# A change to a kernel

A Trainium2 kernel in Tile. Each change is traced through the code before it is run; then its result is given, and at the end why.

## The inputs

From the reference program:

~~~python
D_MODEL = 1024
BATCH = 1
SEQ = 512
DEPTH = 2
HEAD_DIM = 64
BLOCK = 128
A_HEADS = 8
A_KV = 2
WINDOW = 128
B_HEADS = 8
B_KV = 2
GRID_W = 64
C_WIDTH = 512
C_GROUPS = 4
C_GROUP_DIM = C_WIDTH // C_GROUPS
CHUNK = 128
N_BRANCH = 3
BRANCH_WIDTH = 512
ROPE_THETA = 10000.0
MEM_LEN = 256
X_HEADS = 4
X_HEAD_DIM = 128
X_WIDTH = X_HEADS * X_HEAD_DIM
D_FF = 2816
CONV_W = 3
ALPHA = (2 * DEPTH) ** 0.25
BETA = (8 * DEPTH) ** -0.25
LN_EPS = 1e-5
RMS_EPS = 1e-6
A_Q_W = A_HEADS * HEAD_DIM
A_KV_W = A_KV * HEAD_DIM
B_Q_W = B_HEADS * HEAD_DIM
B_KV_W = B_KV * HEAD_DIM
IN_SIZES = (A_Q_W, A_KV_W, A_KV_W, B_Q_W, B_KV_W, B_KV_W, 2 * C_WIDTH, N_BRANCH * D_MODEL)
D_IN = sum(IN_SIZES)
N_EVEN = (DEPTH + 1) // 2
N_ODD = DEPTH // 2
EPS = 1e-6
A_HEADS_2 = 4
A_WIDTH = D_MODEL // 2
HEAD_DIM_2 = A_WIDTH // A_HEADS_2
IDX_HEADS = 16
IDX_DIM = 64
TOPK_MAX = 256
Q_BLOCK = 128
ROPE_THETA_2 = 500000.0
POOL_WINDOWS = (2, 4, 8, 16)
B_WIDTH = D_MODEL - A_WIDTH
IN_AB = sum(AB_SIZES)
def setup_inputs(seed=0):
    out = dict(first_inputs(seed))
    for name, value in second_inputs(seed + 1).items():
        if name != "x":
            out[name + "_2"] = value
    return out
def setup_inputs(seed=0):
    import zlib
    import numpy as np
    out = dict(_drawn_inputs(seed))
    spreads = {}
    factors = {'b_gate': 3.674,
     'a_sink': 8.0,
     'b_q_gain': 8.0,
     'b_k_gain': 8.0,
     'c_ln_g': 7.98,
     'c_ln_b': 7.997,
     'c_bs': 8.0,
     'f_conv_b': 4.037,
     'norm_cross_2': 8.0,
     'norm_mem_2': 5.796,
     'a_q_norm_2': 8.0,
     'a_k_norm_2': 8.0,
     'conv_b_in_2': 5.536,
     'conv_dw_b_2': 3.269,
     'conv_ln_b_2': 6.31,
     'cross_q_norm_2': 8.0,
     'cross_k_norm_2': 8.0}
    for name, (base, spread) in spreads.items():
        noise = np.random.default_rng([zlib.crc32(name.encode()), seed]).standard_normal(out[name].shape)
        drawn = base * np.exp(spread * noise) if base else spread * noise
        out[name] = __import__('jax').numpy.asarray(drawn.astype(out[name].dtype))
    for name, factor in factors.items():
        out[name] = (out[name] * factor).astype(out[name].dtype)
    return out
~~~

## The kernel

This version passes the check below. Parts that the changes do not touch are left out, as marked.

~~~python
from contextlib import ExitStack, contextmanager
import concourse.bass as bass
import concourse.tile as tile
from concourse import mybir
F32 = mybir.dt.float32
F32R = mybir.dt.float32r
I32 = mybir.dt.int32
AF = mybir.ActivationFunctionType
ALU = mybir.AluOpType
AX = mybir.AxisListType
PSUM = bass.MemoryType.PSUM
S = 512
D = 1024
M = 256
NK = 8
DEPTH = 2
ALPHA = (2 * DEPTH) ** 0.25
FC = 22
NEG = -1e30
PV_SPEC = []
for _l in range(DEPTH):
    PV_SPEC += [(f"bg{_l}", 24), (f"cg{_l}", 4), (f"ln1g{_l}", 8), (f"ln1b{_l}", 8), (f"ln2g{_l}", 8),
                (f"ln2b{_l}", 8), (f"ln3g{_l}", 8), (f"ln3b{_l}", 8), (f"fk{_l}", 132), (f"fb{_l}", 44)]
for _l in range(DEPTH):
    PV_SPEC += [(f"nmix{_l}", 8), (f"ncross{_l}", 8), (f"nmem{_l}", 8), (f"nffn{_l}", 8), (f"xqg{_l}", 2), (f"xkg{_l}", 2)]
PV_SPEC += [("pscale", 4), ("cbin", 16), ("dww", 248), ("dwb", 8), ("clg", 8), ("clb", 8), ("aqg", 1), ("akg", 1)]
PV = {}
NV = 0
for _n, _c in PV_SPEC:
    PV[_n] = NV
    NV += _c
ROWS = {}
NR = 0
for _n, _c in [("cb", 512), ("bs", 512), ("gq", 64), ("gqs", 64), ("gk", 64), ("gks", 64), ("sink", 8)]:
    ROWS[_n] = (NR, _c)
    NR += _c
TAGS = {"o": 8, "p": 8, "q": 8, "m": 8, "r": 6, "w": 6, "v": 4, "t": 4, "f": 3, "c": 3}
HALF = (slice(0, 256), slice(256, 512))
FULL = slice(0, 512)
MEM = ({0: "p", "k": "o", "v": "m", "o": "qp"}, {0: "q", "k": "m", "v": "o", "o": "pq"})
POOLW = 2
LATE = 0
ATH = 2
PARTS = ((0, 8), (8, 16), (16, 22))
class Kernel:
    def __init__(self, ctx, tc, d):
        self.tc, self.nc, self.d = tc, tc.nc, d
        p = lambda name, bufs, **k: ctx.enter_context(tc.tile_pool(name=name, bufs=bufs, **k))
        self.cp = p("const", 1)
        self.rp = p("resid", 1)
        self.xp = p("xhl", 8)
        self.wr = p("wraw", 2)
        self.wh = p("wh", 3)
        self.wl = p("wl", 3)
        self.up = p("univ", 1)
        self.sp = p("small", 12)
        self.dp = p("diag", 1)
        ev, od = (lambda n: tuple(range(0, 2 * n, 2))), (lambda n: tuple(range(1, 2 * n, 2)))
        self.taps = [(ev(n), od(m)) for n, m in ((9, 7),) * 5 + ((11, 8),) * 2 + ((16, 7),)]
        self.ps = p("psum", 1, space=PSUM)
        nc = self.nc
        self.pv = self.cp.tile([128, NV], F32, name="pv")
        self.ident = self.cp.tile([128, 128], F32, name="ident")
        self.mask = self.cp.tile([128, 384], F32, name="mask")
        self.ones1 = self.cp.tile([128, 1], F32, name="ones1")
        nc.vector.memset(self.ones1, 1.0)
        self.o128 = self.cp.tile([128, 128], F32, name="o128")
        nc.vector.memset(self.o128, 1.0 / 128)
        self.mhalf = self.cp.tile([128, 1], F32, name="mhalf")
        nc.vector.memset(self.mhalf, -0.5)
        self.x = [self.rp.tile([128, S], F32, name=f"x{k}", tag=f"x{k}") for k in range(NK)]
        self.final = False
        self.ready = []
        self.ahead = []
        self.marks, self.amarks, self.bmarks = [], [], []
        self.tails = {}
        self.after, self.lmarks, self.held, self.rest = [], [], None, iter(())
        self.side, self.pace, self.turn = iter(()), 0, 0
    def consts(self):
        nc, d = self.nc, self.d
        for t, n in ((self.ident, "ident"), (self.mask, "mask"), (self.pv, "pv")):
            nc.sync.dma_start(t, d[n])
        for n, o, c in (("bg0", 0, 24), ("bg1", 0, 24), ("cbin", 8, 8), ("dww", 0, 248), ("clg", 0, 16)):
            v = self.pv[:, PV[n] + o:PV[n] + o + c]
            nc.vector.tensor_scalar(v, v, 0.5, None, op0=ALU.mult)
    def T(self, tag, dt=F32, shape=None):
        return self.up.tile([128, 512] if shape is None else shape, dt, tag=tag, name=tag, bufs=TAGS[tag])
    def sm(self, n, dt=F32):
        return self.sp.tile([128, n], dt, tag="s", name="s")
    def mm(self):
        return self.ps.tile([128, 512], F32, tag="mm", name="mm", bufs=3)
    def po(self):
        return self.ps.tile([128, 512], F32, tag="o", name="po", bufs=1)
    def pst(self):
        return self.ps.tile([128, 512], F32, tag="t", name="pt", bufs=2)
    def pss(self):
        return self.ps.tile([128, 512], F32, tag="s", name="pss", bufs=2)
    def col(self, n, i):
        c = PV[n] + i
        return self.pv[:, c:c + 1]
    @contextmanager
    def behind(self, *marks):
        with ExitStack() as es:
            for m in marks:
                es.enter_context(self.tc.issue_after(m))
            yield
    def mark(self):
        return self.nc.cur_bb.bb.instructions[-1]
    def mm3(self, out, lh, ll, rh, rl, first, last):
        mm = self.nc.tensor.matmul
        mm(out, lh, rh, start=first, stop=False, skip_group_check=True)
        mm(out, lh, rl, start=False, stop=False, skip_group_check=True)
        mm(out, ll, rh, start=False, stop=last, skip_group_check=True)
    def W(self, ap, kc, tag=None):
        nc = self.nc
        f = ap.shape[-1]
        n = 1 if tag is None else 2
        raw = self.wr.tile([128, f], F32, tag="w", name="wraw")
        nc.sync.dma_start(raw, ap)
        h = [self.wh.tile([128, f], F32R, tag="w", name="wh")] if n == 1 else [self.T(tag, F32R) for _ in range(2)]
        l = [self.wl.tile([128, f], F32R, tag="w", name="wl")] if n == 1 else [self.T(tag, F32R) for _ in range(2)]
        e, w, kp = f // n, f // kc, kc // n
        for i in range(n):
            nc.scalar.copy(h[i][:, :e], raw[:, i * e:(i + 1) * e])
        self.turn += 1
        for i in range(n):
            eng = nc.gpsimd if self.pace and self.turn % POOLW == 0 else nc.vector
            eng.tensor_tensor(l[i][:, :e], raw[:, i * e:(i + 1) * e], h[i][:, :e], op=ALU.subtract)
        for _ in range(self.pace):
            next(self.side, None)
        def at(k):
            s = slice(k % kp * w, (k % kp + 1) * w)
            return h[k // kp][:, s], l[k // kp][:, s]
        return at
    def split(self, role, src, n=512, scale=None):
        h, l = self.T(role, F32R), self.T(role, F32R)
        if scale is not None:
            self.nc.scalar.activation(h[:, :n], src, AF.Copy, scale=scale)
            self.nc.vector.scalar_tensor_tensor(l[:, :n], src, scale, h[:, :n], op0=ALU.mult, op1=ALU.subtract)
            return h, l
        self.nc.scalar.copy(h[:, :n], src)
        self.nc.vector.tensor_sub(l[:, :n], src, h[:, :n])
        return h, l
    def lin(self, units, kc, xs, post, n=512, head=0, tail=0, mid=None, tags=(), spare=False):
# ... lines 145 to 147 left out
        for u, tag in zip(units, tags):
# ... lines 149 to 155 left out
            for j in range(u.shape[-1] // kc // 128):
                c = slice(j * 128, (j + 1) * 128)
                def step(out, k, t, first, part=None, at=at, c=c):
                    h, l = at(k)
                    if part is None:
                        self.mm3(out, h[:, c], l[:, c], xs[k][0][:, t], xs[k][1][:, t], first and k == 0, k == kc - 1)
                    elif part == 0:
                        for w in (h, l):
                            self.nc.tensor.matmul(out, w[:, c], xs[k][0][:, t], start=first and k == 0 and w is h,
                                                  stop=False, skip_group_check=True)
                    else:
                        self.nc.tensor.matmul(out, h[:, c], xs[k][1][:, t], start=False, stop=k == kc - 1,
                                              skip_group_check=True)
                if i < head:
                    early.append((i, step))
                    if i == head - 1:
                        ps = [self.mm() if q else self.po() for q in range(head)]
                        for t in HALF:
                            for part in range(2):
                                for k in range(kc):
                                    marks = self.marks[:part + (part and k >= 4)] if t.start == 0 else []
                                    with self.behind(*marks):
                                        for o, (_, f) in zip(ps, early):
# ... lines 179 to 182 left out
                elif i >= total - tail:
                    late.append((i, step))
                    if len(late) == tail:
                        for t in HALF:
                            for q, (n0, f) in enumerate(late):
                                marks = self.marks[:1 + (q == tail - 1)] if t.start and q else []
                                ps = self.mm()
                                with self.behind(*marks):
# ... lines 191 to 196 left out
                else:
                    ps = self.pss() if spare and head < i <= head + 2 else self.mm()
                    for k in range(kc):
                        step(ps[:, :n], k, slice(0, n), True)
                    post(i, ps, FULL)
                i += 1
    def tok(self, units, xs, post, tiles=4, w=256):
        kc = NK // len(units)
        ps = [self.mm() for _ in range(tiles // 2)]
        for ui, u in enumerate(units):
            at = self.ready.pop(0) if self.ready else self.W(u, kc)
            for t in range(tiles):
                for kk in range(kc):
                    k = ui * kc + kk
                    a, b = (z[:, t * 128:(t + 1) * 128] for z in xs[k])
                    o = ps[t // 2][:, (t % 2) * w:(t % 2 + 1) * w]
                    self.mm3(o, a, b, *at(kk), k == 0 and t % 2 == 0, k == NK - 1)
        for p in range(tiles // 2):
            post(p, ps[p][:, :2 * w].rearrange("p (t c) -> p t c", t=2))
    def tok_head(self, items, xs):
        for p in range(2):
            ps = [self.mm() for _ in items]
            for part in range(2):
                if p == 0 and part:
                    next(self.rest, None)
                for k in range(NK):
                    m = [] if p else self.marks if part and k >= 5 else self.lmarks[:(part or k >= 2) + (part or k >= 5)]
                    with self.behind(*m):
                        for o, (at, _, w) in zip(ps, items):
                            h, l = at(k)
                            if o is ps[0]:
                                for b in (h, l)[:2 - part]:
                                    self.nc.tensor.matmul(o[:w, :256], b, xs[k][part][:, HALF[p]], skip_group_check=True,
                                                          start=k == 0 and b is h and part == 0, stop=part == 1 and k == NK - 1)
                                continue
                            for t in range(2):
                                x = xs[k][part][:, (2 * p + t) * 128:(2 * p + t + 1) * 128]
                                for b in (h, l)[:2 - part]:
                                    self.nc.tensor.matmul(o[:, t * w:(t + 1) * w], x, b, skip_group_check=True,
                                                          start=k == 0 and t == 0 and b is h and part == 0,
                                                          stop=part == 1 and k == NK - 1)
            for o, (_, post, w) in zip(ps, items):
                post(p, o[:w, :256] if o is ps[0] else o[:, :2 * w].rearrange("p (t c) -> p t c", t=2))
# ... lines 240 to 243 left out
    def rstd(self, v, n):
        t = self.sm(n)
        if n <= 8:
            e = self.nc.gpsimd
            y = self.sm(n)
            e.tensor_tensor(y, v, self.mhalf.to_broadcast([128, n]), op=ALU.pow)
# ... lines 250 to 258 left out
        for _ in range(3):
# ... lines 260 to 263 left out
    def colsum(self, out, src, n=512, first=True, last=True):
        for i in range(n // 128):
            self.nc.tensor.matmul(out[:, i:i + 1], src[:, i * 128:(i + 1) * 128], self.ones1,
                                  start=first and i == 0, stop=last, skip_group_check=True)
        return self.mark()
    def bcast(self, out, v):
        for i in range(v.shape[-1]):
            self.nc.tensor.matmul(out[:, i * 128:(i + 1) * 128], v[:, i:i + 1].to_broadcast([128, 128]), self.ident,
                                  start=True, stop=True)
        return self.mark()
    def ln_new(self, eng=None):
        return {"c": None, "d": None, "q": None, "e": eng or self.nc.vector}
    def sq_add(self, st, src, c, first=False):
        nc = self.nc
        if st["q"] is None:
            st["q"], first = self.T("f"), True
        if first:
            nc.scalar.activation(st["q"][:, c], src[:, c], AF.Square)
            return
        sq = self.T("f")
        nc.scalar.activation(sq[:, c], src[:, c], AF.Square)
        nc.vector.tensor_add(st["q"][:, c], st["q"][:, c], sq[:, c])
    def squares(self, st, c):
        sq = {}
        def square(k):
            sq[k] = self.T("r")
            self.nc.scalar.activation(sq[k][:, c], self.x[k][:, c], AF.Square)
        def add(k):
            if k == 0:
                st["q"] = sq[0]
            else:
                self.nc.vector.tensor_add(st["q"][:, c], st["q"][:, c], sq[k][:, c])
        return [square, add]
    def ln_chunk(self, st, xs, m, c):
        nc = self.nc
        self.sq_add(st, xs[m], c, m == 0)
        if m == 1:
            if st["d"] is None:
                st["d"] = self.T("c")
            nc.vector.tensor_add(st["d"][:, c], xs[0][:, c], xs[1][:, c])
        elif m > 1:
            st["e"].tensor_tensor(st["d"][:, c], st["d"][:, c], xs[m][:, c], op=ALU.add)
    def ln_pilot(self, st, x, c):
        ps = self.pst()
        n = x.shape[-1]
        self.nc.tensor.matmul(ps[:, :n], self.o128, x, start=True, stop=True)
        if st["c"] is None:
            st["c"] = self.T("c")
        self.nc.scalar.copy(st["c"][:, c], ps[:, :n])
    def ln_stats(self, st, c, eps):
        nc = self.nc
        g = nc.gpsimd
        ps = self.pst()
        self.colsum(ps[:, 0:2], st["d"][:, c], 256)
        cm = self.colsum(ps[:, 2:4], st["q"][:, c], 256, first=False)
        mv = self.sm(4)
        nc.scalar.activation(mv, ps[:, 0:4], AF.Copy, scale=1.0 / D)
        m, v = mv[:, 0:2], mv[:, 2:4]
        t = self.sm(2)
        g.tensor_tensor(t, m, m, op=ALU.mult)
        g.tensor_tensor(v, v, t, op=ALU.subtract)
        g.tensor_scalar(v, v, eps, None, op0=ALU.add)
        y = self.rstd(v, 2)
        mr = self.sm(2)
        g.tensor_tensor(mr, m, y, op=ALU.mult)
        self.taken = [self.mark()]
        bc = self.pss()
        self.bcast(bc, y)
        self.marks = self.lmarks = [cm, self.bcast(bc[:, 256:], mr)]
        return bc
    def pipe(self, n, stages, strict=True):
        for step in range(n + len(stages) - 1):
            for j in reversed(range(len(stages))):
                if 0 <= step - j < n:
                    with self.behind(*(self.tails.values() if strict else [])):
                        stages[j](step - j)
                    m = self.mark()
                    self.tails[m.engine] = m
    def ln_apply(self, bc, xs, g, b, c, post, own=2):
# ... lines 343 to 347 left out
        def scale(k):
            nc.vector.tensor_tensor(x(k), x(k), bc[:, :256], op=ALU.mult)
            marks[:] = [self.mark()]
        def centre(k):
            if k % own == own - 1:
                nc.gpsimd.tensor_tensor(x(k), x(k), mb[:, :256], op=ALU.subtract)
            else:
                nc.vector.tensor_sub(x(k), x(k), bc[:, 256:])
        def affine(k):
            if own == 1 and k % 2:
                nc.gpsimd.tensor_scalar(x(k), x(k), self.col(g, k), self.col(b, k), op0=ALU.mult, op1=ALU.add)
            else:
                nc.scalar.activation(x(k), x(k), AF.Identity, bias=self.col(b, k), scale=self.col(g, k))
                marks[1:] = [self.mark()]
# ... lines 362 to 366 left out
    def xpair(self):
        return tuple(self.xp.tile([128, S], F32R, tag=t, name=t) for t in ("xh", "xl"))
    def xsplit(self, out, src, c):
        def high(k):
            if k >= len(out):
                out.append(self.xpair())
            self.nc.scalar.copy(out[k][0][:, c], src(k))
        def low(k):
            self.nc.vector.tensor_sub(out[k][1][:, c], src(k), out[k][0][:, c])
        return [high, low]
    def rms_stats(self, st, c):
        nc = self.nc
        ps = self.pst()
        with self.behind(*self.after):
            cm = self.colsum(ps[:, 0:2], st["q"][:, c], 256)
        v = self.sm(2)
        nc.scalar.activation(v, ps[:, 0:2], AF.Copy, scale=1.0 / D, bias=1e-6)
        self.taken = [self.mark()]
        rs = self.pss()
        self.marks = [cm, self.bcast(rs, self.rstd(v, 2))]
        return rs
    def rms_apply(self, rs, g, c, out):
        t = {}
        def scale(k):
            t[k] = self.T("w")[:, c]
            self.nc.vector.scalar_tensor_tensor(t[k], self.x[k][:, c], self.col(g, k), rs[:, :256], op0=ALU.mult, op1=ALU.mult)
            if c.start:
                self.bmarks = [self.mark()]
            else:
                self.amarks = [self.mark()]
        self.pipe(NK, [scale] + self.xsplit(out, lambda k: t[k], c))
    def last(self, units, kc, xs, resid, norm, tail=4, head=0, tags=()):
# ... lines 399 to 402 left out
        def hold():
            next(ga)
            self.held = [] if tail == NK else None
        def first():
            next(ga)
            self.summed = self.mark()
        def release():
            with self.behind(self.summed):
                for f in self.held:
                    f()
            self.held = None
            list(ga)
        mid = {0: hold, 3: first, 7: release} if tail == NK else {0: hold}
        self.lin(units, kc, xs, resid, head=head, tail=tail, mid=mid, tags=tags)
        for i, a in enumerate(self.ahead):
            with self.behind(*(self.taken if tail == NK and i else [])):
                self.ready.append(self.W(*a))
        if tail == NK:
            next(gb)
            next(gb)
            self.rest = gb
        else:
            self.finish(ga, gb)
    def finish(self, *gens):
        gens = list(gens)
        while gens:
            gens = [g for g in gens if next(g, None) is not None]
    def resid_ln(self, st):
        nc, pre, adds = self.nc, {}, {}
        def post(n, ps, c):
# ... lines 433 to 438 left out
            if n not in pre or not whole:
                pre[n] = 1
                f = FULL if whole else c
                with self.behind(*[adds[m] for m in (n - 2,) if whole and m in adds]):
                    nc.vector.scalar_tensor_tensor(self.x[n][:, f], self.x[n][:, f], ALPHA, st["c"][:, f], op0=ALU.mult,
                                                   op1=ALU.subtract)
# ... lines 445 to 470 left out
        def norm(c):
            st2 = {"q": None}
            bc = self.ln_stats(st, c, 1e-5)
            yield 1
            if nxt is None:
                self.ln_apply(bc, self.x, g, b, c, self.xsplit(out, lambda k: self.x[k][:, c], c))
                return
            self.ln_apply(bc, self.x, g, b, c, self.squares(st2, c))
            yield 2
            rs = self.rms_stats(st2, c)
            yield 3
            self.rms_apply(rs, nxt, c, out)
# ... lines 483 to 488 left out
            def conv(c, ps):
                a = self.T("w")
                nc.scalar.activation(a, ps, AF.Identity, bias=self.col(f"fb{l}", c), scale=self.col(f"fk{l}", 44 + c))
                nc.vector.scalar_tensor_tensor(a[:, 1:], ps[:, :S - 1], self.col(f"fk{l}", c), a[:, 1:],
                                               op0=ALU.mult, op1=ALU.add)
                nc.vector.scalar_tensor_tensor(a[:, :S - 1], ps[:, 1:], self.col(f"fk{l}", 88 + c), a[:, :S - 1],
                                               op0=ALU.mult, op1=ALU.add)
                return a
            def post(i, ps, _):
                c = c0 + i // 2
                if i % 2 == 0:
                    a = conv(c, ps)
                    nc.scalar.activation(a, a, AF.Gelu)
                    pend.append(a)
                else:
                    b = conv(FC + c, ps)
                    a = pend.pop()
                    nc.vector.tensor_tensor(b, a, b, op=ALU.mult)
                    hid.append(self.split("op"[len(hid) // 4], b))
# ... lines 508 to 515 left out
    def to_fm(self, role, srcs, ps=None, scale=None):
        ps = ps or self.pst()
        for i, a in enumerate(srcs):
            self.nc.tensor.transpose(ps[:, i * 128:(i + 1) * 128], a, self.ident)
        n = 128 * len(srcs)
        return self.split(role, ps[:, :n], n, scale)
# ... lines 522 to 525 left out
        def tb(o, c0, c1):
            a = tab[:, o + 2 * p * dh:o + (2 * p + 2) * dh].rearrange("p (t c) -> p t c", t=2)[:, :, c0:c1]
            return a[:, :, None, :].to_broadcast([128, 2, nh, c1 - c0])
# ... lines 529 to 539 left out
    def rope_part(self, x, tab, p, nh, dh, rot):
        g = self.nc.gpsimd
        xv = x.rearrange("p t (h c) -> p t h c", h=nh)
        half = rot // 2
        w = 4 * rot
        def tb(o, c0, c1):
            a = tab[:, o + 2 * p * rot:o + (2 * p + 2) * rot].rearrange("p (t c) -> p t c", t=2)[:, :, c0:c1]
            return a[:, :, None, :].to_broadcast([128, 2, nh, c1 - c0])
# ... lines 548 to 555 left out
    def pt_av(self, out, pap, nkt, qr, vap, first=True, last=True, keep=None):
        nc = self.nc
        for kt in range(nkt):
# ... lines 559 to 570 left out
            self.mm3(out[:, q0 * 128:q1 * 128], vh, vl, h[:, :n], l[:, :n], first and kt == 0, last and kt == nkt - 1)
    def wt(self, l, g):
        return [self.d[f"wt{l}"][g, i] for i in range(2)]
    def heads_ab(self, l, br, xs, tabs, mid=None):
# ... lines 575 to 579 left out
        def sumsq(ps, nh, o):
            n = 2 * nh * 64
            sq = self.T("v")
            sqv = sq[:, :n].rearrange("p (t c) -> p t c", t=2)
            nc.scalar.activation(sqv, ps, AF.Square)
            nc.vector.reduce_sum(ss[:, o:o + 2 * nh], sq[:, :n].rearrange("p (h c) -> p h c", c=64), axis=AX.X)
        for u in range(2):
            def post(p, ps, u=u):
                qt[u, p] = self.T("w", shape=[128, 2, 256])
                if isb:
                    sumsq(ps, 4, (u * 2 + p) * 8)
                    self.rope(ps, qt[u, p], tabs[0], p, 4, 64, 2, 16)
                else:
                    self.rope(ps, qt[u, p], tabs, p, 4, 64, 1, 32)
# ... lines 594 to 624 left out
        Q = [self.to_fm("q", [qt[c // 2, t // 2][:, t % 2, (c % 2) * 128:(c % 2 + 1) * 128] for t in range(4)]) for c in range(4)]
        Kt = self.to_fm("r", [kt[t // 2][:, t % 2, :] for t in range(4)])
        return Q, Kt, V, rs
    def attn_a(self, qkv, sink):
        nc = self.nc
        Q, (kh, kl), V, _ = qkv
# ... lines 631 to 633 left out
        for c in range(4):
            o = self.po()
            for half in range(2):
                hd = c + 4 * half
                r = slice(64 * half, 64 * half + 64)
                P = []
# ... lines 640 to 662 left out
                def pap(qt, kt):
                    o0 = (kt - max(0, qt - 1)) * 128
                    return P[qt][:, o0:o0 + 128]
# ... lines 666 to 669 left out
    def attn_b(self, qkv):
# ... lines 671 to 673 left out
        for c in range(4):
            o = self.po()
            for half in range(2):
                r = slice(64 * half, 64 * half + 64)
                P = []
# ... lines 679 to 698 left out
    def gating(self, l, xs, cb, bs, oc):
        nc, d = self.nc, self.d
        ug = []
        def pu(n, ps, _):
            t = self.T("m")
            nc.scalar.activation(t, ps, AF.Gelu)
            ug.append(t)
# ... lines 706 to 708 left out
            def pv(p, ps, u=u):
                t = self.T("v", shape=[128, 2, 256])
                nc.scalar.activation(t, ps, AF.Gelu)
                vt[u, p] = t
                for i in range(2):
                    nc.vector.bn_stats(st[2 * p + i][:, 6 * u:6 * u + 6], t[:, i])
# ... lines 715 to 739 left out
        E = self.T("f")
# ... lines 741 to 778 left out
    def mix(self, l, xs):
# ... lines 780 to 783 left out
        sink = self.cp.tile([128, 8], F32, tag="sink", name="sink")
# ... lines 785 to 788 left out
        g = self.gating(l, xs, cb, bs, oc)
        next(g)
        qkv = self.heads_ab(l, "a", xs, ta, lambda: next(g))
        oa = self.attn_a(qkv, sink)
        mrg = {}
# ... lines 794 to 809 left out
        for k in range(NK):
            h, lo = self.xpair()
            nc.scalar.activation(h, mrg[k], AF.Copy, scale=0.5)
            nc.vector.scalar_tensor_tensor(lo, mrg[k], 0.5, h, op0=ALU.mult, op1=ALU.subtract)
            ms.append((h, lo))
# ... lines 815 to 819 left out
    def split2(self, role, src, eng=None):
        h, lo = self.T(role, F32R, [128, 2, M]), self.T(role, F32R, [128, 2, M])
        self.nc.scalar.copy(h, src)
        a = self.mark()
        (eng or self.nc.vector).tensor_tensor(lo, src, h, op=ALU.subtract)
        self.smarks = a, self.mark()
        return h, lo
    def mem_split(self, role, name, rs=None, gain=None, tmp="f", eng=None):
        out = []
        for q in range(4):
            t = self.T(tmp, shape=[128, 2, M])
            self.nc.sync.dma_start(t, self.d[name][:, 2 * q:2 * q + 2])
            if rs is not None:
                for i in range(2):
                    if eng:
                        self.nc.scalar.activation(t[:, i], t[:, i], AF.Copy, scale=self.col(gain, 2 * q + i))
                        eng.tensor_tensor(t[:, i], t[:, i], rs, op=ALU.mult)
                    else:
# ... lines 838 to 845 left out
        def pk(i, ps, _):
            if i % 2 == 0:
                cur[:] = [self.T("r", F32R, [128, 2, M]), self.T("r", F32R, [128, 2, M])]
            h, lo = (c[:, i % 2] for c in cur)
            self.nc.scalar.copy(h, ps[:, :M])
            self.nc.vector.tensor_sub(lo, ps[:, :M], h)
            K.append((h, lo))
# ... lines 853 to 856 left out
    def softmax_pairs(self, smm, bias, escale):
        nc = self.nc
        P = []
# ... lines 860 to 875 left out
    def x1(self, l, xs):
        nc, d = self.nc, self.d
        K, V = self.kv1(l)
# ... lines 879 to 881 left out
        Q = [(self.T("m", F32R), self.T("m", F32R)) for _ in range(4)]
        O = [(self.T("p", F32R), self.T("p", F32R)) for _ in range(4)]
        sc = 1.0 / float(128) ** 0.5
        def part(out, src, c):
            nc.scalar.copy(out[0][:, c], src)
            a = self.mark()
            nc.vector.tensor_sub(out[1][:, c], src, out[0][:, c])
            self.pmarks = a, self.mark()
        def pe(f):
            f()
# ... lines 892 to 894 left out
            def f():
                for t in range(2):
                    s = slice((2 * p + t) * 128, (2 * p + t + 1) * 128)
                    self.mm3(ps[:, t * M:(t + 1) * M], Q[h][0][:, s], Q[h][1][:, s], K[h][0], K[h][1], t == 0, True)
# ... lines 899 to 910 left out
        def turn(u):
            tp, pt = self.pst(), P[u]
            def f():
                for kt in range(2):
                    for t in range(2):
                        nc.tensor.transpose(tp[:, kt * M + t * 128:kt * M + (t + 1) * 128], pt[:, t, kt * 128:(kt + 1) * 128],
                                            self.ident)
            pe(f)
            P[u] = self.split("t", tp)
        def weigh(u):
            p, h = divmod(u, 4)
            o, (th, tl) = self.po(), P[u]
            def f():
                c = slice((h % 2) * 128, (h % 2 + 1) * 128)
                for kt in range(2):
                    v, k = V[h // 2], slice(kt * M, (kt + 1) * M)
                    self.mm3(o[:, :M], v[0][:, kt, c], v[1][:, kt, c], th[:, k], tl[:, k], kt == 0, kt == 1)
            pe(f)
            part(O[h], o[:, :M], HALF[p])
        def query(i):
            o = self.mm()
            def f():
                for k in range(NK):
                    h, lo = wq[i](k)
                    self.mm3(o[:, :256], h, lo, xs[k][0][:, HALF[1]], xs[k][1][:, HALF[1]], k == 0, k == NK - 1)
            pe(f)
            part(Q[i], o[:, :256], HALF[1])
            done[i] = self.pmarks
        def proj(n, c=HALF[0]):
            o = self.mm()
            def f():
                j = slice((n % 2) * 128, (n % 2 + 1) * 128)
                for k in range(4):
                    h, lo = wo[n // 2](k)
                    self.mm3(o[:, :256], h[:, j], lo[:, j], O[k][0][:, c], O[k][1][:, c], k == 0, k == 3)
            pe(f)
            post(n, o[:, :256], c)
        P = {}
# ... lines 949 to 955 left out
        done = {-1: self.pmarks}
        st, out = self.ln_new(nc.gpsimd), []
        post = self.resid_ln(st)
        self.amarks = self.bmarks = []
# ... lines 960 to 969 left out
        ga, gb = norm(HALF[0]), norm(HALF[1])
        next(ga)
        for n in range(8):
            proj(n, HALF[1])
# ... lines 974 to 976 left out
    def resid_rms(self, st):
        def post(n, ps, c):
            x = self.x[n][:, c]
            self.nc.vector.tensor_add(x, x, ps)
            if st is not None:
                self.sq_add(st, self.x[n], c)
            elif self.final:
                self.nc.sync.dma_start(self.d["out"][:, n], self.x[n])
        return post
    def end2(self, units, kc, xs, nxt, tags, head=0):
        if nxt is None:
            self.final = True
            self.last(units, kc, xs, self.resid_rms(None), None)
            return None
        st, out = {"q": None}, []
        def norm(c):
            rs = self.rms_stats(st, c)
            yield 1
            self.rms_apply(rs, nxt, c, out)
        self.last(units, kc, xs, self.resid_rms(st), norm, head=head, tags=tags)
        return out
    def ab_first(self):
        d = self.d
        return [(d["wab"][6, 0], 4, "p"), (d["wik"][0], NK, None), (d["wab"][6, 1], 4, None), (d["wab"][7, 0], 4, None),
                (d["wab"][7, 1], 4, "m")]
    def ab(self, xs, nxt):
# ... lines 1003 to 1009 left out
        iw = self.cp.tile([128, 64], F32, tag="iw", name="iw")
        ikt = []
        def pik(p, fm):
# ... lines 1013 to 1015 left out
            for i in range(2):
                nc.tensor.transpose(ps[:, i * 80:(i + 1) * 80], f[:80, i * 128:(i + 1) * 128], self.ident[:80, :80])
            ps = ps[:, :160].rearrange("p (t c) -> p t c", t=2)
            nc.scalar.copy(t[:, :, 0:64], ps[:, :, 0:64])
# ... lines 1020 to 1028 left out
        def iq(u):
            def piq(p, ps):
                t = self.T("w", shape=[128, 2, 256])
                nc.scalar.copy(t, ps)
                self.rope_part(t, ti, p, 4, 64, 16)
                it[u].append(t)
            return piq
# ... lines 1036 to 1067 left out
            def post(p, ps):
                t = self.T("q", shape=[128, 2, 256])
                i = (o // 2) * 16 + (u * 2 + p) * 4
                for j in range(4):
                    c = slice((j % 2) * 128, (j % 2 + 1) * 128)
                    nc.scalar.activation(t[:, j // 2, c], ps[:, j // 2, c], AF.Square, accum_out=ss[:, i + j:i + j + 1])
                nc.scalar.copy(t, ps)
                self.taken = [self.mark()]
                self.rope_part(t, rt[o // 2], p, 2, 128, 32)
                tok[w, u, p] = t
            tok2(o + u, post)
        for u in range(4):
            if u > 1:
                tok2(6 + u, iq(u))
            for c in range(2):
                Q = self.to_fm("op"[u // 2], [it[u][t // 2][:, t % 2, c * 128:(c + 1) * 128] for t in range(4)])
                if u == 3 and c:
                    qk("q", 0)
                with self.behind(*(self.taken if u == 3 and c else [])):
                    for h in range(4 * u + 2 * c, 4 * u + 2 * c + 2):
                        for qt in range(1, 4):
                            score(h, qt, Q)
        def topk():
            for qt in range(1, 4):
                n, acc = (qt + 1) * 128, sel[qt]
                for _ in range(16):
                    m8 = self.sm(8)
                    nc.vector.max(m8, acc[:, :n])
                    nc.vector.match_replace(acc[:, :n], m8, acc[:, :n], -3e38)
                    yield
                nc.vector.tensor_scalar(acc[:, :n], acc[:, :n], -2e38, NEG, op0=ALU.is_ge, op1=ALU.mult)
# ... lines 1099 to 1103 left out
        def pu(g, ps, _):
# ... lines 1105 to 1107 left out
            for j in range(g + 1):
                s = 1 << j
                nx = self.T("r" if j == g else "v")
                nc.gpsimd.tensor_tensor(nx[:, s:], cur[:, s:], cur[:, :S - s], op=ALU.add)
                nc.gpsimd.tensor_copy(nx[:, :s], cur[:, :s])
                cur = nx
            w = 2 << g
# ... lines 1115 to 1123 left out
            def pv(p, ps, u=u):
                V[u, p] = self.split2("m", ps)
                vm.append(self.smarks)
# ... lines 1127 to 1130 left out
        rq = self.cp.tile([128, 16], F32, tag="rq", name="rq")
        nc.vector.tensor_scalar(rq, rs[:, 0:16], 128 ** -0.5, None, op0=ALU.mult)
        for u in range(2):
            for p in range(2):
                t, i = tok["k", u, p], 16 + (u * 2 + p) * 4
                for j in range(4):
                    c = slice((j % 2) * 128, (j % 2 + 1) * 128)
                    nc.scalar.activation(t[:, j // 2, c], t[:, j // 2, c], AF.Copy, scale=rs[:, i + j:i + j + 1])
        self.kvs = self.kv2_steps(0)
        for _ in range(2):
            next(self.kvs)
        for _ in self.side:
            pass
        self.pace = 0
        pw = self.W(d["poolw"], 4)
        O = []
        for g in range(4):
# ... lines 1148 to 1151 left out
            t = self.T("v")
            nc.scalar.activation(t, ps, AF.Copy, scale=self.col("pscale", g))
            h, lo = self.xpair()
            nc.scalar.copy(h, t)
            nc.vector.tensor_sub(lo, t, h)
            O.append((h, lo))
        A = []
        def front(h):
# ... lines 1160 to 1163 left out
            P = []
# ... lines 1165 to 1183 left out
        def back(h, P):
            o = self.po()
            c = slice((h % 2) * 128, (h % 2 + 1) * 128)
            self.pt_av(o, lambda qt, kt: P[qt][:, kt * 128:(kt + 1) * 128], 4, lambda kt: (kt, 4),
                       lambda kt: tuple(a[:, kt % 2, c] for a in V[h // 2, kt // 2]))
            oh, ol = self.xpair()
            nc.scalar.copy(oh, o)
            nc.vector.tensor_sub(ol, o, oh)
            A.append((oh, ol))
        P = [front(0)]
        for h in range(4):
            if h < 3:
                P.append(front(h + 1))
            if h < 4:
                next(self.kvs)
            back(h, P[h])
        O = A + O
        return self.end2([d["woab"][u] for u in range(8)], NK, O, nxt, "qqNN")
    def conv(self, xs, nxt):
        nc, d = self.nc, self.d
        hs, st = [], self.ln_new()
        pend = []
        wt = self.T("c", F32R)
        taps = self.pv[:, PV["dww"]:PV["dww"] + 248]
        nc.scalar.copy(wt[:, 0:248], taps)
        nc.vector.tensor_sub(wt[:, 256:504], taps, wt[:, 0:248])
        wt = wt.bitcast(F32)
        def post(i, ps, _):
            c = i // 2
            PE, PL = self.taps[c]
            if i % 2 == 0:
                a = self.T("w")
                nc.scalar.activation(a, ps, AF.Identity, bias=self.col("cbin", c))
                pend.append(a)
                return
            a = pend.pop()
            t = self.T("w")
            nc.scalar.activation(t, ps, AF.Tanh, scale=0.5, bias=self.col("cbin", 8 + c))
            nc.vector.scalar_tensor_tensor(a, t, 1.0, a, op0=ALU.add, op1=ALU.mult)
            w = lambda s: self.col("dww", (30 - s) * 8 + c)
            ah, al = self.split("t", a)
            acc = self.po() if c % 3 == 2 else self.pss()
            for s in PE:
                o = (30 - s) * 8 + c
                dg = self.dp.tile([128, 256], F32R, tag="dg", name="dg", bufs=3)
                for j in range(2):
                    nc.scalar.activation(dg[:, j * 128:(j + 1) * 128], self.ident, AF.Copy,
                                         scale=wt[:, 256 * j + o:256 * j + o + 1])
                self.mm3(acc[:, s:], dg[:, 0:128], dg[:, 128:256], ah[:, :S - s], al[:, :S - s], s == 0, s == PE[-1])
            pa = None
            for s in PL:
                p = self.T("v")
                nc.scalar.activation(p[:, s:], a[:, :S - s], AF.Copy, scale=w(s))
                if pa is None:
                    pa = p
                else:
                    nc.gpsimd.tensor_tensor(pa[:, s:], pa[:, s:], p[:, s:], op=ALU.add)
            h, own = self.T("p"), None
            for s in range(31):
                if s in PE or s in PL:
                    continue
                if c < NK - 1:
                    nc.vector.scalar_tensor_tensor(acc[:, s:], a[:, :S - s], w(s), acc[:, s:], op0=ALU.mult, op1=ALU.add)
                elif own is None:
                    own = self.T("w"), s
                    nc.vector.tensor_scalar(own[0][:, s:], a[:, :S - s], w(s), None, op0=ALU.mult)
                else:
                    nc.vector.scalar_tensor_tensor(own[0][:, s:], a[:, :S - s], w(s), own[0][:, s:], op0=ALU.mult, op1=ALU.add)
            s = PL[0]
            nc.vector.scalar_tensor_tensor(h[:, s:], acc[:, s:], self.col("dwb", c), pa[:, s:], op0=ALU.add, op1=ALU.add)
            if s:
                nc.vector.tensor_scalar(h[:, :s], acc[:, :s], self.col("dwb", c), None, op0=ALU.add)
            if own:
                s = own[1]
                nc.vector.tensor_add(h[:, s:], h[:, s:], own[0][:, s:])
            hs.append(h)
            if c == 0:
                self.ln_pilot(st, h, FULL)
            nc.vector.tensor_sub(h, h, st["c"])
            self.ln_chunk(st, hs, c, FULL)
            if c >= 4:
                next(kv, None)
        self.mem = self.mem_scaled(1)
        kv = self.kvs = self.kv2_steps(1)
        self.lin([d["cwin"][u] for u in range(16)], NK, xs, post, head=3)
        out = []
        def silu(c):
            t = {}
            def tanh(k):
                t[k] = self.T("w")[:, c]
                nc.scalar.activation(t[k], hs[k][:, c], AF.Tanh)
            def gate(k):
                nc.vector.scalar_tensor_tensor(t[k], t[k], 1.0, hs[k][:, c], op0=ALU.add, op1=ALU.mult)
            return [tanh, gate] + self.xsplit(out, lambda k: t[k], c)
        bc = [self.ln_stats(st, c, 1e-6) for c in HALF]
        for _ in kv:
            pass
        units = [d["cwout"][u] for u in range(8)]
        self.ready = [self.W(u, NK, t) for u, t in zip(units, ("t", "v", None, None))]
        with self.behind(*self.taken):
            for c, b in zip(HALF, bc):
                self.ln_apply(b, hs, "clg", "clb", c, silu(c), 1)
        return self.end2(units, NK, out, nxt, "qqNN", head=3)
    def mem_stats(self):
        st = {"q": None}
        for q in range(4):
            t = self.T("m", shape=[128, 2, M])
            self.nc.sync.dma_start(t, self.d["mem2T"][:, 2 * q:2 * q + 2])
            for i in range(2):
                self.sq_add(st, t[:, i], slice(0, M))
        ps = self.pst()
        self.colsum(ps[:, 0:2], st["q"][:, 0:M], M)
        v = self.sm(2)
        self.nc.scalar.activation(v, ps[:, 0:2], AF.Copy, scale=1.0 / D, bias=1e-6)
        r = self.rstd(v, 2)
        self.memr = self.cp.tile([128, 2], F32, tag="memr", name="memr")
        self.nc.vector.tensor_copy(self.memr, r)
    def mem_scaled(self, l):
        rs = self.pss()
        self.bcast(rs, self.memr)
        rs, eng = rs[:, :M], None
        if l == 0:
            t, eng = self.T("w"), self.nc.gpsimd
            self.nc.scalar.copy(t[:, :M], rs)
            rs = t[:, :M]
        return self.mem_split(MEM[l][0], "mem2T", rs, f"nmem{l}", "fw"[l == 0], eng)
    def kv2_steps(self, l):
        nc, d = self.nc, self.d
        ms = self.mem
        g = self.cp.tile([128, 2], F32, tag="gqk", name="gqk")
        nc.vector.tensor_tensor(g, self.pv[:, PV[f"xqg{l}"]:PV[f"xqg{l}"] + 2], self.pv[:, PV[f"xkg{l}"]:PV[f"xkg{l}"] + 2],
                                op=ALU.mult)
        K, V = self.kv = [], []
        for u in range(4):
            def post(p, ps):
                kt, ss = self.T("r", shape=[128, 2, M]), self.sm(2)
                for t in range(2):
                    nc.scalar.activation(kt[:, t], ps[:, t], AF.Square, accum_out=ss[:, t:t + 1])
                v = self.sm(2)
                nc.vector.tensor_scalar(v, ss, 1.0 / 256, 1e-6, op0=ALU.mult, op1=ALU.add)
                r = self.rstd(v, 2)
                for t in range(2):
                    nc.scalar.activation(kt[:, t], ps[:, t], AF.Copy, scale=r[:, t:t + 1])
                tp = self.pst()
                for c in range(2):
                    for t in range(2):
                        nc.tensor.transpose(tp[:, (c * 2 + t) * 128:(c * 2 + t + 1) * 128], kt[:, t, c * 128:(c + 1) * 128],
                                            self.ident)
                h, lo = (self.T(MEM[l]["k"], F32R, [128, 2, M]) for _ in range(2))
                for c in range(2):
                    s = tp[:, c * M:(c + 1) * M]
                    nc.scalar.activation(h[:, c], s, AF.Copy, scale=g[:, c:c + 1])
                    nc.vector.scalar_tensor_tensor(lo[:, c], s, g[:, c:c + 1], h[:, c], op0=ALU.mult, op1=ALU.subtract)
                K.append((h, lo))
# ... lines 1338 to 1342 left out
    def x2(self, l, xs, nxt):
        nc, d = self.nc, self.d
        K, V = self.kv
        while len(K) + len(V) < 6 + LATE:
            next(self.kvs)
        Q, O, pend = [], [], {}
        def post(i, ps, _):
# ... lines 1350 to 1363 left out
            def smm(out, qt, first):
                s = slice(qt * 128, (qt + 1) * 128)
                for c in range(2):
                    q = Q[2 * h + c]
                    self.mm3(out, q[0][:, s], q[1][:, s], K[h][0][:, c], K[h][1][:, c], first and c == 0, c == 1)
            if h == ATH:
                next(self.kvs, None)
            P = self.softmax_pairs(smm, lambda nm, p: nc.vector.tensor_tensor(nm, nm, r[:, 2 * p:2 * p + 2], op=ALU.mult),
                                   lambda qt: r[:, qt:qt + 1])
            if h == 3:
                next(self.kvs, None)
            keep = {}
            for j in range(2):
# ... lines 1377 to 1386 left out
            def post(i, ps, _):
                if i % 2 == 0:
                    t = self.T("w")
                    nc.scalar.activation(t, ps, AF.Tanh, scale=0.5)
                    nc.vector.scalar_tensor_tensor(t, t, 1.0, ps, op0=ALU.add, op1=ALU.mult)
                    pend.append(t)
                else:
                    t = pend.pop()
                    nc.vector.scalar_tensor_tensor(t, t, 0.5, ps, op0=ALU.mult, op1=ALU.mult)
                    hid.append(self.split("op"[len(hid) // 4], t))
# ... lines 1397 to 1401 left out
def program(tc, d, only=None):
    with ExitStack() as ctx:
        K = Kernel(ctx, tc, d)
# ... lines 1405 to 1421 left out
        if seq[0][0] == "mix":
            pass
        elif seq[0][0] in gain:
            st = {"q": None}
# ... lines 1426 to 1429 left out
        else:
            K.pipe(NK, K.xsplit(xs, lambda k: K.x[k], FULL))
        if only is not None and seq[0][0] == "x1":
            K.mem = K.mem_split("o", "memT")
        if only is not None and ("ffn1", 1) not in seq:
            K.mem_stats()
            if seq[0][0] == "x2":
                K.mem = K.mem_scaled(seq[0][1])
                K.kvs = K.kv2_steps(seq[0][1])
                next(K.kvs)
        for i, (name, l) in enumerate(seq):
            nxt = seq[i + 1] if i + 1 < len(seq) else (None, None)
            g = f"{gain[nxt[0]]}{nxt[1]}" if nxt[0] in gain else None
            if name == "ffn1" and l == 1:
                K.mem_stats()
            K.ahead = []
# ... lines 1446 to 1464 left out
def pack(inp):
# ... lines 1466 to 1468 left out
    def fm(a, n):
        return np.ascontiguousarray(a.reshape(NK, 128, n).transpose(1, 0, 2))
    def units(w, width=128):
        k, n = w.shape
        kc = k // 128
        return np.ascontiguousarray(w.reshape(kc, 128, n // width, width).transpose(2, 1, 0, 3)).reshape(n // width, 128, kc * width)
    def tunits(w):
        k, n = w.shape
        a = w.reshape(2, 4, 128, n // 256, 256).transpose(3, 0, 2, 1, 4)
        return np.ascontiguousarray(a).reshape(n // 256, 2, 128, 1024)
    o["xT"] = fm(np.asarray(inp["x"])[0].T, S)
    o["ident"] = np.eye(128, dtype=f)
    q = np.arange(128)
    mask = np.zeros((128, 384), f)
# ... lines 1483 to 1513 left out
    for l in range(DEPTH):
# ... lines 1515 to 1523 left out
        o[f"wu{l}"] = units(wi[:, 1536:2048])
        o[f"wt{l}"] = tunits(wi[:, np.concatenate([r(2048, 2560), cols(0), r(512, 768), cols(768), r(1280, 1536)])])
        o[f"wg{l}"] = units(wi[:, 2560:])
        wb = g("w_branch")[l]
# ... lines 1528 to 1540 left out
    def table(theta, d, pos):
        e = -np.arange(d // 2, dtype=f) * f(2.0 / d)
        inv = np.power(np.float64(theta), e.astype(np.float64)).astype(f)
        ang = (pos.astype(f)[:, None] * inv[None, :]).astype(np.float64)
        c, s = np.cos(ang).astype(f), np.sin(ang).astype(f)
        return np.concatenate([c, c], 1), np.concatenate([-s, s], 1)
    def tiles(a):
        return a.reshape(4, 128, -1).transpose(1, 0, 2).reshape(128, -1)
# ... lines 1549 to 1567 left out
    def table2(rot):
        half = rot // 2
        e = -np.arange(half, dtype=f) * f(2.0) / f(rot)
        inv = np.power(np.float64(500000.0), e.astype(np.float64)).astype(f)
        ang = (pos.astype(f)[:, None] * inv[None, :]).astype(np.float64)
        c, s = np.cos(ang).astype(f), np.sin(ang).astype(f)
        return np.concatenate([tiles(np.concatenate([c, c], 1)), tiles(np.concatenate([-s, s], 1))], 1)
# ... lines 1575 to 1585 left out
def kernel(**inputs):
    import numpy as np
    import concourse.bacc as bacc
    from concourse.bass_utils import run_bass_kernel_spmd as run
    nc = bacc.Bacc("TRN2", target_bir_lowering=False, num_devices=1)
    arrays = pack(inputs)
    d = {n: nc.dram_tensor(n, a.shape, mybir.dt.from_np(a.dtype), kind="ExternalInput").ap() for n, a in arrays.items()}
    d["out"] = nc.dram_tensor("out", (128, NK, S), F32, kind="ExternalOutput").ap()
    with tile.TileContext(nc, schedule_with_timeline_sim=True) as tc:
        program(tc, d)
    r = run(nc, [arrays], core_ids=[0]).results[0]["out"]
    return np.ascontiguousarray(r.transpose(2, 1, 0).reshape(1, S, D))
~~~

## The check

Each version is built for the chip and then run in the instruction-level simulator with its race detector on. The run must end, and the outputs must be finite and agree with the reference within bounds. A version can fail by a data race, a semaphore race, a deadlock, NaN or inf, wrong values, a read of memory that it has not written, or a refusal by the build. The simulator fills memory that was never written with NaN and refuses most reads of bytes that still belong to an earlier tile. Tile gives a tile its slot at its first write; tiles of one tag take their slots in the order in which the code first writes them, while other ready work may be reordered; a deadlock over slots is found when the kernel is built.

## Change 1, to the kernel above

~~~diff
--- before.py
+++ after.py
@@ -41,6 +41,7 @@
 POOLW = 2
 LATE = 0
 ATH = 2
+CV = 3
 PARTS = ((0, 8), (8, 16), (16, 22))
 class Kernel:
     def __init__(self, ctx, tc, d):
@@ -1276,8 +1277,8 @@
                 nc.vector.scalar_tensor_tensor(t[k], t[k], 1.0, hs[k][:, c], op0=ALU.add, op1=ALU.mult)
             return [tanh, gate] + self.xsplit(out, lambda k: t[k], c)
         bc = [self.ln_stats(st, c, 1e-6) for c in HALF]
-        for _ in kv:
-            pass
+        for _ in range(CV):
+            next(kv)
         units = [d["cwout"][u] for u in range(8)]
         self.ready = [self.W(u, NK, t) for u, t in zip(units, ("t", "v", None, None))]
         with self.behind(*self.taken):
~~~

### Trace

1. The hunks. Hunk one adds the module constant `CV = 3`. Hunk two replaces the drain `for _ in kv: pass` in `conv` by `for _ in range(CV): next(kv)`. It touches the generator `kv2_steps(1)`, the tiles in `self.mem`, K and V under tags "m" and "o", PSUM tag "mm", and the order of everything after it. No shape or index changes.

2. Name check. Does `CV` collide? The printed code reads `CV` only in the new line, and the loop variable `_` is harmless. `kv` is assigned before `self.lin(...)` as `kv = self.kvs = self.kv2_steps(1)`, so both names are one generator.

3. How many steps has the generator? Its tail is left out (inside kv2_steps), so the count comes from printed users. The K part is `for u in range(4)`, with `K.append((h, lo))` in each post. M = 256 is two token tiles and a pair per post, so four K entries. `x2` runs `while len(K) + len(V) < 6 + LATE`, then has one `next(self.kvs, None)` at `h == ATH` (2) and one at `h == 3`. Six plus two is eight: K0..K3, V0..V3, one per step.

4. Trips in `conv`. `if c >= 4: next(kv, None)` fires at c = 4, 5, 6, 7: steps 1 to 4, K0..K3. The new loop takes steps 5, 6, 7: V0, V1, V2. Does the bare `next` raise StopIteration? With eight steps the seventh still yields, so it does not. Step 8, V3, remains suspended.

5. Is V3 produced before it is read? In `x2(1)`, `len(K) + len(V)` is 7, so the while loop makes no trip. At h = 2 `next(self.kvs, None)` emits V3; at h = 3 the default absorbs exhaustion. V3 serves head 3, so as to emission order the write comes first. That suspicion closes at `if h == ATH:`.

6. What does V3 read? The value projection contracts over the scaled memory, `ms = self.mem`. For l = 1, `self.mem = self.mem_scaled(1)` calls `mem_split(MEM[l][0], ...)` with `MEM[1][0]` = "q". `mem_split` loops `for q in range(4)`, and `split2` takes two tiles of the role each time: 8 tiles. `TAGS` gives "q": 8. All eight "q" slots are held, and all four quarters of D = 1024 are needed by any projection, V3 included. Formerly the last reader came in the drain; now it comes inside `x2`.

7. Who takes "q" in between? `return self.end2(units, NK, out, nxt, "qqNN", head=3)`. `end2` passes `tags` to `last`, which passes them to `lin`. How `lin` lays the four tags over eight units is left out, but `W` with a tag takes `[self.T(tag, F32R) for _ in range(2)]` twice: 4 tiles per unit. Two "q" units take 8 tiles, every slot of the tag. Their first write is `nc.scalar.copy(h[i][:, :e], ...)`, which needs a slot that the memory tiles must free.

8. Can the release come first by reordering? The memory tiles are freed only when V3's matmuls, traced in `x2`, are done. V3 writes a PSUM tile from `tok`, `ps = [self.mm() for _ in range(tiles // 2)]`, tag "mm" with 3 bufs. Tiles of one tag are first written in code order. The `cwout` matmuls of the "q" units write "mm" tiles traced earlier (the late branch has `ps = self.mm()`), so V3's "mm" tile must come after them. Besides, V3 follows the query and softmax work of `x2`, whose `xs` is the output of this same `end2`, and which also uses "mm".

9. The cycle: the "q" weight copy waits for a slot of `self.mem`; that slot waits for V3's matmul; V3's PSUM tile waits for the earlier "mm" tiles to be first written; those wait for the "q" weights. More buffers are nowhere given.

10. Contrast with l = 0. `ab` also leaves steps open across an `end2(..., "qqNN")`, yet `MEM[0][0]` is "p", and the tags there are "q". The late step therefore holds no slot that its `end2` asks for. The same laziness at l = 1 meets "q" against "q".

11. Remaining places. `self.ready` takes tags "t", "v", None, None, which the memory tiles do not hold. V3 moved later leaves two "o" slots unclaimed until `x2`; the later "o" users are traced after it. No new operand reaches an engine, so legality is unchanged.

12. Weighing. The names and the step count hold, and V3 precedes its use in trace order. The slot cycle over "q" and "mm" does not depend on schedule, and would be met when the kernel is built, before any value is computed. The remaining doubt is the unseen part of `lin` and of the generator. The forecast is a deadlock over slots.

Verdict before the run: it deadlocks (chance of passing: 8 in 100).

### Result

The version deadlocked.

~~~text
DeadlockException: Deadlock detected!
Tile wraw_28249 (needed by I-28250, InstDMACopy from kernel.py::120) is waiting for a slot of tag 'w' of pool 'wraw' (bufs=2); all of that tag's slots are held by wraw_28229, wraw_28239.
Tile q_28231 (needed by I-28235, InstTensorCopy from kernel.py::125) is waiting for a slot of tag 'q' (without tag= or offset=, a tile's tag is its name) of pool 'univ' (bufs=8); all of that tag's slots are held by q_25769, q_25770, q_25777, q_25778, q_25785, q_25786, q_25793, q_25794.
If the tiles on a line above must be live at the same time, raise bufs= for their tag or give some of them another tag.
  line 1595, in kernel: with tile.TileContext(nc, schedule_with_timeline_sim=True) as tc:
~~~

## Why change 1 failed

Another version passed the same check. Against the failing version:

~~~diff
--- before.py
+++ after.py
@@ -39,9 +39,9 @@
 FULL = slice(0, 512)
 MEM = ({0: "p", "k": "o", "v": "m", "o": "qp"}, {0: "q", "k": "m", "v": "o", "o": "pq"})
 POOLW = 2
+DGP = 20
 LATE = 0
 ATH = 2
-CV = 3
 PARTS = ((0, 8), (8, 16), (16, 22))
 class Kernel:
     def __init__(self, ctx, tc, d):
@@ -57,7 +57,7 @@
         self.sp = p("small", 12)
         self.dp = p("diag", 1)
         ev, od = (lambda n: tuple(range(0, 2 * n, 2))), (lambda n: tuple(range(1, 2 * n, 2)))
-        self.taps = [(ev(n), od(m)) for n, m in ((9, 7),) * 5 + ((11, 8),) * 2 + ((16, 7),)]
+        self.taps = [(ev(n), od(m)) for n, m in ((8, 8),) * 5 + ((10, 9),) * 2 + ((16, 7),)]
         self.ps = p("psum", 1, space=PSUM)
         nc = self.nc
         self.pv = self.cp.tile([128, NV], F32, name="pv")
@@ -1228,8 +1228,11 @@
                 o = (30 - s) * 8 + c
                 dg = self.dp.tile([128, 256], F32R, tag="dg", name="dg", bufs=3)
                 for j in range(2):
-                    nc.scalar.activation(dg[:, j * 128:(j + 1) * 128], self.ident, AF.Copy,
-                                         scale=wt[:, 256 * j + o:256 * j + o + 1])
+                    v = wt[:, 256 * j + o:256 * j + o + 1]
+                    if j and s in PE[:DGP]:
+                        nc.gpsimd.tensor_scalar(dg[:, j * 128:(j + 1) * 128], self.ident, v, None, op0=ALU.mult)
+                    else:
+                        nc.scalar.activation(dg[:, j * 128:(j + 1) * 128], self.ident, AF.Copy, scale=v)
                 self.mm3(acc[:, s:], dg[:, 0:128], dg[:, 128:256], ah[:, :S - s], al[:, :S - s], s == 0, s == PE[-1])
             pa = None
             for s in PL:
@@ -1277,8 +1280,8 @@
                 nc.vector.scalar_tensor_tensor(t[k], t[k], 1.0, hs[k][:, c], op0=ALU.add, op1=ALU.mult)
             return [tanh, gate] + self.xsplit(out, lambda k: t[k], c)
         bc = [self.ln_stats(st, c, 1e-6) for c in HALF]
-        for _ in range(CV):
-            next(kv)
+        for _ in kv:
+            pass
         units = [d["cwout"][u] for u in range(8)]
         self.ready = [self.W(u, NK, t) for u, t in zip(units, ("t", "v", None, None))]
         with self.behind(*self.taken):
~~~

`mem_scaled(1)` splits the scaled memory into tag "q" (`MEM[1][0]`). There are four quarters and two tiles each, which makes the eight holders the message lists, from q_25769 to q_25794. `kv2_steps(1)` takes them as `ms = self.mem`; that each of its steps reads them is inferred, since its `tok` calls are left out.

With `for _ in range(CV): next(kv)`, `conv` runs four steps at c = 4..7 and then three more. By the printed users' count of eight, one step is left for `next(self.kvs, None)` in `x2`.

`end2(units, NK, out, nxt, "qqNN", head=3)` comes first. Its two "q" units need 2 × 4 = 8 slots. The copy `nc.scalar.copy(h[i][:, :e], ...)` for q_28231 waits for a slot, so its raw tile is not freed. wraw_28229 and wraw_28239 fill both raw slots, and the DMA for wraw_28249 waits.

The last step's own weight load likely needs a later "w" raw tile, and its matmuls a later "mm" tile. First writes within a tag go in code order, so the memory tiles stay held. The message does not name that last reader.

Restoring `for _ in kv: pass` traces all readers before the "q" weights, which cures the cycle. The passing version also changes `self.taps` and the engine of some `dg` writes, but the kernel before the change passed without those edits and differs from the failing one only in the drain and the constant `CV`. The deciding rule, stated in the check, is that slots are given at first write, in code order within a tag; the message shows only the waiting tiles and the holders.

On a chip. The build stops while the instructions are being ordered, so no program exists and nothing reaches a chip.

The trace in hindsight. The forecast was right. Steps 6 to 9 decided it: `MEM[1][0]` is "q", `TAGS` gives eight, the memory takes eight, and two "qq" units ask for eight. The message confirms the holders and the waiting weight copy.

Step 9 closed the cycle through "mm", a route the message does not name. It shows the two-slot `wraw` tag, which steps 8 and 9 left out.

Steps 3 to 5 rest on the left-out tail of `kv2_steps`, inferred from its users. Step 7 rests on unseen lines of `lin`. The result settles that some reader of the memory tiles was still pending and that the "q" units ask for those slots. It does not confirm the count of eight steps.

To carry over. When a change leaves steps of a generator for later, find which tiles those steps still read. Check whether any code traced before them claims more slots of that tag than those tiles leave free, and follow the small shared tags (raw weights, PSUM) that the late step must also pass through in order.
